# A change to a kernel

A Trainium2 kernel in raw Bass. Each change is traced through the code before it is run; then its result is given, and at the end why.

## The inputs

From the reference program:

~~~python
D_MODEL = 2048
BATCH = 1
SEQ = 256
DEPTH = 1
CHUNK = 64
EPS = 1e-6
N_MOD = 9
D_FF = 5632
SSD_D_INNER = 2048
SSD_HEAD_DIM = 64
SSD_HEADS = SSD_D_INNER // SSD_HEAD_DIM
SSD_GROUPS = 8
SSD_STATE = 128
SSD_CONV = 4
SSD_XBC = SSD_D_INNER + 2 * SSD_GROUPS * SSD_STATE
ATT_HEADS = 16
ATT_KV_HEADS = 4
ATT_HEAD_DIM = 128
ATT_WIDTH = ATT_HEADS * ATT_HEAD_DIM
ATT_KV_WIDTH = ATT_KV_HEADS * ATT_HEAD_DIM
IDX_HEADS = 16
IDX_HEAD_DIM = 64
TOPK_MAX = 256
Q_BLOCK = 128
ALIBI_MAX_BIAS = 8.0
N_BRANCH = 2
IN_SPLITS = (SSD_D_INNER, SSD_XBC, SSD_HEADS, ATT_WIDTH, ATT_KV_WIDTH, ATT_KV_WIDTH,
             IDX_HEADS * IDX_HEAD_DIM, IDX_HEAD_DIM, IDX_HEADS, N_BRANCH * D_MODEL)
D_IN_PROJ = sum(IN_SPLITS)
kernel_name = 'hybrid_ssd_dsa_macaron_block'
~~~

The reference program's inputs, by name, type and shape:

~~~text
x: float32 [1, 256, 2048]
c: float32 [1, 2048]
positions: int32 [1, 256]
w_ada: float32 [1, 2048, 18432]
b_ada: float32 [1, 18432]
norm_ffn1: float32 [1, 2048]
ffn1_w1: float32 [1, 2048, 5632]
ffn1_w3: float32 [1, 2048, 5632]
ffn1_w2: float32 [1, 5632, 2048]
norm_mix: float32 [1, 2048]
w_in: float32 [1, 2048, 14448]
ssd_conv_w: float32 [1, 4, 4096]
ssd_conv_b: float32 [1, 4096]
ssd_dt_bias: float32 [1, 32]
ssd_a_log: float32 [1, 32]
ssd_d: float32 [1, 32]
ssd_norm: float32 [1, 2048]
q_norm: float32 [1, 128]
k_norm: float32 [1, 128]
w_br_ssd: float32 [1, 2048, 2048]
w_br_att: float32 [1, 2048, 2048]
w_out: float32 [1, 2048, 2048]
norm_ffn2: float32 [1, 2048]
ffn2_w1: float32 [1, 2048, 5632]
ffn2_w3: float32 [1, 2048, 5632]
ffn2_w2: float32 [1, 5632, 2048]
~~~

## The kernel

This version passes the check below. Parts that the changes do not touch are left out, as marked.

~~~python
from contextlib import ExitStack
import numpy as np
import concourse.bass as bass
from concourse import mybir
F32 = mybir.dt.float32
F32R = mybir.dt.float32r
I32 = mybir.dt.int32
ALU = mybir.AluOpType
ACT = mybir.ActivationFunctionType
AX = mybir.AxisListType
P = 128
T = 256
HALF = T // P
D = 2048
KT = D // P
FF = 5632
NB = 512
FBLK = FF // NB
QB = D // NB
UNIT = 2 * NB
UPB = KT // 2
RAW = 4
SPLIT = 4
LAG = 3
WIDE = T + 32
SHIFT = slice(T, T + 2)
# ... lines 27 to 31 left out
ADA_DEEP = 8
# ... lines 33 to 35 left out
ADA_FIRST = 4
ADA_SHARE = (1, 4, 7)
N_SHARE = len(ADA_SHARE)
ADA_PEELED = (0, 2)
ADA_TRIP = 2
# ... lines 41 to 47 stand in the diff
ADA_MIX = ADA_FIRST + ADA_PEELED[0] + ADA_TRIP * (TRIPS[0] + 1)
ADA_MIXED = 3
ADA_MERGE = ADA_MIX + ADA_MIXED
# ... lines 51 to 73 left out
class At:
    def __init__(self, n0, per=0, trip=0):
        self.n0, self.per, self.trip = n0, per, trip
    def __add__(self, k):
        return At(self.n0 + k, self.per, self.trip)
    def slot(self, ring):
        assert self.per % ring == 0
        return self.n0 % ring
    def count(self, each=1, plus=0):
        n = self.n0 // each + plus
        if self.per == 0:
            return n
        assert self.per % each == 0
        return self.trip * (self.per // each) + n
def build(nc, x, c, positions, w_ada, b_ada, norm_ffn1, ffn1_w1, ffn1_w3, ffn1_w2, norm_mix, w_in,
# ... lines 89 to 93 left out
    def place(name, offset, shape, dt=F32):
        return nc.alloc_sbuf_tensor_at(name, [P, *shape], dt, offset=origin + offset)
# ... lines 96 to 99 left out
    KB = 1024
    raw = place("raw", region(RAW * UNIT * 4), [RAW, UNIT])
    w_hi = place("w_hi", region(SPLIT * UNIT * 4), [SPLIT, UNIT], F32R)
    w_lo = place("w_lo", region(SPLIT * UNIT * 4), [SPLIT, UNIT], F32R)
    xT_hi = place("xT_hi", region(KT * T * 4), [KT, T], F32R)
    xT_lo = place("xT_lo", region(KT * T * 4), [KT, T], F32R)
    xT_raw = place("xT_raw", base[0] - KT * T * 4, [KT, T])
# ... lines 107 to 113 left out
    modT = place("modT", region(144 * 4), [144])
# ... lines 115 to 156 left out
    at_temp = (base[0] + 2 * P - 1) // (2 * P) * (2 * P)
    ada_raw = place("ada_raw", at_temp, [ADA_RING, ADA_COLS])
# ... lines 159 to 165 stand in the diff
    aT_raw = place("aT_raw", at_temp + 68 * KB, [BANDS, UNIT // BANDS])
    aT2_hi = place("aT2_hi", at_temp + 56 * KB, [4, T], F32R)
# ... lines 168 to 186 left out
    oT_hi = place("oT_hi", at_temp + 52 * KB, [KT, T], F32R)
# ... lines 188 to 190 left out
    conv = place("conv", at_y + 9 * KB, [4, T])
# ... lines 192 to 219 left out
    gate_rows = place("gate_rows", at_temp + 53 * KB, [P])
    gate_mix = place("gate_mix", at_temp + 8 * KB, [QB, NB])
# ... lines 222 to 228 stand in the diff
    gate_dram = nc.dram_tensor("gate_rows", (3, KT, P), F32).ap()
    act_dram = nc.dram_tensor("act_bands", (P, BANDS, UNIT // BANDS), F32).ap()
# ... lines 231 to 234 left out
    psum = ctx.enter_context(nc.psum_tensor("psum", [P, 8, NB], F32))
# ... lines 236 to 240 left out
    unit_done = sem("unit_done")
# ... lines 242 to 263 left out
    staged = sem("staged")
    row_mean = sem("row_mean")
    row_ready = sem("row_ready")
# ... lines 267 to 273 left out
    xlo_ready = sem("xlo_ready")
    uhi_ready = sem("uhi_ready")
    ulo_ready = sem("ulo_ready")
    shift_hi = sem("shift_hi")
    shift_lo = sem("shift_lo")
    row_copied = sem("row_copied")
    plain_scaled = sem("plain_scaled")
    plain_shifted = sem("plain_shifted")
    silu_ready = sem("silu_ready")
    prod_ready = sem("prod_ready")
# ... lines 284 to 287 left out
    ahi_ready = sem("ahi_ready")
    alo_ready = sem("alo_ready")
    y_added = sem("y_added")
    y_zero = sem("y_zero")
    gate_turned = sem("gate_turned")
    gate_copied = sem("gate_copied")
# ... lines 294 to 373 left out
    FFN_UNITS = FBLK * 3 * UPB
# ... lines 375 to 379 left out
    MIX = FFN_UNITS
    FRONT = MIX + 2 * UPB
    FRONT_COLS = SSD_H + G0 - KI0
    FRONT_KT = KT // 2
# ... lines 384 to 387 left out
    end = [s + UPB for s in start]
    M0 = end[-1]
# ... lines 390 to 392 left out
    MEND = M1 + (QB - 1) * MBODY
# ... lines 394 to 398 left out
    att_start = [start[at_block["q"] + 2], start[at_block["q"] + 3], M0, M0 + UPB]
    att_slot = [att_start[a // 4] + 2 * (a % 4) for a in range(HEADS)]
    ffn_base = [0, MEND + UPB]
    Y_ADDS = [0, (FBLK - 1 + QB - 1) * QB]
    Y_MIX = (FBLK - 1) * QB
# ... lines 404 to 412 stand in the diff
    PIECES = SET_START[-1]
    LATE = (43, 8)
    def some(w, block, units):
        return [(w, block, u) for u in units]
    EARLY = (some("w3", 1, (0, 1)) + some("w1", 0, (0,)) + some("w1", 2, (0, 1)) + some("w1", 0, (1,))
# ... lines 418 to 434 left out
    ADDED = [(0, at_unit["w3", 1, 5], 4), (1, at_unit["w1", 2, 5], 4), (0, at_unit["w3", 1, 7], 4),
# ... lines 436 to 469 left out
    def early_source(n):
        w, block, u = EARLY[n]
        w1, w3, w2 = ffn_w[0]
# ... lines 473 to 477 left out
    MOVED_AT = 8
# ... lines 479 to 486 left out
    mod_cols = lambda chunk: slice(chunk * KT, (chunk + 1) * KT)
    def rows_cols(w, row, cols):
        return w[row:row + 2 * P, cols].rearrange("(k p) n -> p k n", p=P)
    def blocked(o):
        f, i = divmod(o.n0, FBLK)
        return BLOCKED_FROM[f] <= i < FBLK - 1
    def moves_before(o):
        return o - BLOCKED_FROM[0] if o < FBLK else BLOCKED[0] + o - FBLK - BLOCKED_FROM[1]
# ... lines 495 to 501 stand in the diff
    def ffn_sources(f, first, i):
# ... lines 503 to 509 stand in the diff
            return [rows_cols(w3, 2 * P * u, cols) for u in range(UPB)] + ffn_w2_sources(w2_rows)
        return ([rows_cols(w1, 2 * P * u, cols) for u in range(UPB)] + ffn_w2_sources(w2_rows)
                + [rows_cols(w3, 2 * P * u, cols) for u in range(UPB)])
    def ffn_w2_sources(w2_rows):
        return [rows_cols(w2_rows, 2 * P * k, slice(q * NB, (q + 1) * NB)) for q in range(QB) for k in range(2)]
    def closing_sources(f):
        w1, w3, w2 = ffn_w[f]
        cols = slice((FBLK - 1) * NB, FBLK * NB)
# ... lines 518 to 533 left out
    def ada_slot(m):
        first, merge, ffn2 = ADA_FIRST * KT, ADA_MERGE * KT, ADA_FFN2 * KT
# ... lines 536 to 543 left out
        before = landed + ((ffn2 - merge) // 2 if slot >= 2 else 0)
# ... lines 545 to 547 left out
        tile, count = SET_TILES[e]
# ... lines 549 to 557 left out
        return sum(1 for i in ADA_SHARE if i < m)
# ... lines 559 to 578 left out
    def mixed_step(n):
        if n in FRONT_UNITS:
# ... lines 581 to 588 stand in the diff
    as2 = lambda t: t.rearrange("p (k n) -> p k n", k=2)
    def by_tokens(t, half):
# ... lines 591 to 600 left out
    def _(sp):
# ... lines 602 to 606 left out
        def load_ada(m, source):
            slot, _, free = ada_slot(m)
# ... lines 609 to 616 left out
        for f in range(2):
# ... lines 618 to 649 left out
            for n in range(MIX, M0):
# ... lines 651 to 658 left out
                if n in FRONT_UNITS:
                    s = At(n).slot(RAW)
                    rows = slice((n - FRONT) * FRONT_KT * P, (n - FRONT + 1) * FRONT_KT * P)
                    dst = raw[:, s, 0:FRONT_KT * FRONT_COLS].rearrange("p (k n) -> p k n", k=FRONT_KT)
# ... lines 663 to 669 left out
                if mixed_step(n) and mixed_step(n)[1] is not None:
                    e, k, _ = mixed_step(n)
# ... lines 672 to 682 left out
            last = slice((QB - 1) * NB, QB * NB)
# ... lines 684 to 704 left out
    def _(pool):
# ... lines 706 to 735 left out
        def load_first(m):
# ... lines 737 to 749 left out
            for r, source in enumerate(sources):
                size = ADA_COLS // len(sources)
                dst = ada_row(slot)[:, r * size:(r + 1) * size].rearrange("p (c n) -> p c n", c=2)
# ... lines 753 to 817 left out
    def _(act):
# ... lines 819 to 824 left out
        row = 0
        for v, count in ((c, 16), (norm_ffn1, 16), (norm_mix, 16), (norm_ffn2, 16), (ssd_norm, 16),
                         (ssd_conv_b, 32), (q_norm, 1), (k_norm, 1)):
# ... lines 828 to 832 left out
        def cast_units(upto):
            while done[0] < upto:
                cast(At(done[0]))
                done[0] += 1
        def cast(n):
# ... lines 838 to 844 left out
            nc.scalar.activation(w_hi[:, n.slot(SPLIT), 0:size], raw[:, n.slot(RAW), 0:size], ACT.Copy).then_inc(hi_ready, 1)
        def small_loads():
            def spread(dst, src):
                act.dma_start(dst, src.rearrange("(o n) -> o n", o=1).broadcast_to((P, src.shape[0]))).then_inc(pos_in, 16)
# ... lines 849 to 857 left out
        def square(f, q):
# ... lines 859 to 863 left out
                                           accum_out=ssum[:, half, q:q + 1])
# ... lines 865 to 871 stand in the diff
                for k in range(2):
# ... lines 873 to 880 stand in the diff
            for q in range(QB):
                square(0, q)
            act.wait_ge(rstd_ready, 1)
            for half in range(HALF):
                nc.scalar.activation(y[:, half, :], h[:, half, :], ACT.Copy, scale=rstd[:, half:half + 1]).then_inc(xn_ready, 1)
            for j in range(UPB):
                stage(0, j)
            cast_units(2)
            rows_of_set(0)
            cast_units(SPLIT)
        def gate_copy(k):
# ... lines 892 to 899 stand in the diff
                    col = mod_cols((0, 3, 6)[f]).start + 2 * j + k
# ... lines 901 to 907 stand in the diff
                if j >= 2:
                    act.wait_ge(xlo_ready, j - 1)
                for k in range(2):
                    col = 2 * j + k
                    ins = nc.scalar.activation(norm_tmp[:, j % 2, k, :], xT_raw[:, col, :], ACT.Identity,
# ... lines 913 to 915 left out
                nc.scalar.activation(xT_hi[:, 2 * j:2 * j + 2, :], norm_tmp[:, j % 2], ACT.Copy).then_inc(xhi_ready, 1)
        def keep(i):
            act.wait_ge(unit_done, KEPT_TO[i] + 1)
            nc.scalar.activation(kept(i), psum[:, 4:4 + HALF, :], ACT.Copy).then_inc(part_kept, 1)
        def silu_kept(o, i):
            act.wait_ge(part_added, [a[0] for a in ADDED[2:]].index(i) + 3)
            act.wait_ge(prod_ready, o)
            nc.scalar.activation(silu_a[:], kept(i), ACT.Silu).then_inc(silu_ready, 1)
# ... lines 924 to 929 stand in the diff
            for half in range(HALF):
                ins = nc.scalar.activation(by_tokens(aT_hi, half), by_bands(half), ACT.Copy)
            ins.then_inc(ahi_ready, 1)
        def act_hi(o, bank=4, dst=aT_hi):
            act.wait_ge(act_turned, turns(o).count(plus=1))
            nc.scalar.activation(dst[:], psum[:, bank:bank + 2, :].rearrange("p b (k t) -> p (b k) t", k=2),
                                 ACT.Copy).then_inc(ahi_ready, 1)
        def early():
            for n in range(SPLIT, len(EARLY)):
# ... lines 939 to 947 left out
                if n - 3 == at_unit["w1", 0, 7]:
                    act.wait_ge(unit_done, n - 2)
# ... lines 950 to 953 left out
                if n - 3 == at_unit["w1", 1, 7]:
                    act.wait_ge(unit_done, n - 2)
# ... lines 956 to 959 left out
        def ffn(f):
            n0 = ffn_base[f]
            o0 = f * FBLK
# ... lines 963 to 979 stand in the diff
                        cast(n + u)
                    else:
                        cast_units(n.n0 + u + 1)
                    if u == MOVED_AT and blocked(o):
                        moved_hi(o, n)
                    if u == 7 and not blocked(o):
                        act_hi(o)
                    if u == UPB - 1 + LAG:
                        act.wait_ge(unit_done, (n + UPB).count())
# ... lines 989 to 998 left out
            for u in range(2 * UPB):
# ... lines 1000 to 1004 left out
                if u == UPB - 1 + LAG:
                    act.wait_ge(unit_done, n + UPB)
# ... lines 1007 to 1016 left out
        def close_tail(f, n):
            cast_units(n + 12)
            for q in range(QB):
                if q < QB - 1:
                    act.wait_ge(h_ready, (f - 1) * QB + q + 1)
# ... lines 1022 to 1038 stand in the diff
        def conv_in(b):
            act.wait_ge(unit_done, end[b])
# ... lines 1041 to 1047 left out
            if b == 0:
                act.wait_ge(plain_scaled, 1)
# ... lines 1050 to 1062 left out
            for k in range(4):
                ins = nc.scalar.activation(conv[:, k, :], psum[:, pair(b) + k // 2, (k % 2) * T:(k % 2 + 1) * T],
                                           ACT.Identity, scale=convT[:, 96 + channel + k:97 + channel + k],
                                           bias=vecT[:, 80 + channel + k:81 + channel + k])
            ins.then_inc(pair_read[b % 2], 1)
        def conv_silu(b):
            act.wait_ge(taps, 12 * (b + 1))
            i = WBLOCKS[b][1]
            dst = {"xs": conv, "b": bT, "c": cT}[kind[b]]
            first = 0 if kind[b] == "xs" else 4 * i
# ... lines 1073 to 1075 left out
        def xs_out(b):
# ... lines 1077 to 1079 left out
            for g in range(2):
                for half in range(HALF):
                    src = xs_raw[:].rearrange("p b (g k s c) -> p g s k b c", g=2, s=HALF, c=32)[:, g, half]
                    dst = xs[:, 2 * i + g, half, :].rearrange("p (k b c) -> p k b c", b=BANDS, c=32)
# ... lines 1084 to 1167 left out
        def probs_exp(a):
            act.wait_ge(logits_ready, a + 1)
            for half in range(HALF):
                ins = nc.scalar.activation(probs[:, a % 2, half, :], probs[:, a % 2, half, :], ACT.Exp,
                                           bias=row_max[:, a % 2, half:half + 1],
# ... lines 1173 to 1183 left out
        def gate_out(n, b, which):
# ... lines 1185 to 1187 left out
            dst = (sg0, sg1)[which]
# ... lines 1189 to 1293 left out
    def _(dve):
# ... lines 1295 to 1300 left out
        def sub_units(upto):
            while done[0] < upto:
                sub(At(done[0]))
                done[0] += 1
        def ada_add(m, k):
            slot, landed, _ = ada_slot(m)
# ... lines 1307 to 1319 left out
        def fold(e, which=range(ADA_COLS // FOLD_COLS)):
# ... lines 1321 to 1326 left out
            for c in which:
# ... lines 1328 to 1331 left out
                dst = where[:, c * blocks:(c + 1) * blocks] if e.per == 0 else where[:, 0, c * blocks:(c + 1) * blocks]
                nc.vector.tensor_reduce(dst, fold_tmp[:].rearrange("p (b r) -> p b r", r=FOLD), AX.X, ALU.add).then_inc(fold_step, 1)
        def mods_out(i, bank):
            e, last = BATCHES[i]
# ... lines 1336 to 1374 left out
        def ada_first(m):
# ... lines 1376 to 1378 left out
            acc, row = ada_acc[e % 2], ada_row(m % ADA_DEEP)
# ... lines 1380 to 1420 left out
        def lo(f, j):
# ... lines 1422 to 1432 left out
            ins.then_inc(xlo_ready, 1)
        def norm_first():
# ... lines 1435 to 1447 left out
            for n in range(done[0], SUM_LAST + 2):
                early_step(n)
# ... lines 1450 to 1472 stand in the diff
        def row_scale(f, j):
            if j == 0:
                dve.wait_ge(row_ready, f)
            dve.wait_ge(staged, UPB * f + j + 1)
            if j >= 2:
                dve.wait_ge(xlo_ready, UPB * f + j - 1)
# ... lines 1479 to 1514 stand in the diff
            dve.wait_ge(prod_ready, o.count(plus=1))
            for half in range(HALF):
                ins = nc.vector.transpose(act_blk[:].rearrange("p c (k s t) -> p s k c t", s=HALF, t=32)[:, half],
                                          act_tok[:, half, :].rearrange("p (k c t) -> p k c t", c=BANDS, t=32))
            ins.then_inc(act_blocked, 1)
        def moved_lo(o):
            dve.wait_ge(ahi_ready, o.count(plus=1))
            for half in range(HALF):
                ins = nc.vector.tensor_tensor(by_tokens(aT_lo, half), by_bands(half), by_tokens(aT_hi, half), ALU.subtract)
            ins.then_inc(alo_ready, 1)
        def act_lo(o, bank=4, hi=aT_hi, lo=aT_lo):
            dve.wait_ge(ahi_ready, o.count(plus=1))
            nc.vector.tensor_tensor(lo[:], psum[:, bank:bank + 2, :].rearrange("p b (k t) -> p (b k) t", k=2),
                                    hi[:], ALU.subtract).then_inc(alo_ready, 1)
        def y_add(o, q, n, banks=(6, 4, 6, 4)):
            bank = banks[q]
            dve.wait_ge(unit_done, n.count())
            if o.n0 in (0, Y_MIX, Y_ADDS[1]) or o.per:
                dve.wait_ge(y_zero, 1 if o.n0 < Y_MIX else 2 if o.n0 < Y_ADDS[1] else 3)
            if o.n0:
                dve.wait_ge(y_added, o.count())
            cols = slice(q * NB, (q + 1) * NB)
            nc.vector.tensor_tensor(y[:, :, cols], psum[:, bank:bank + HALF, :], y[:, :, cols], ALU.add).then_inc(y_added, 1)
        def add_kept(count):
            i, last, bank = ADDED[count]
# ... lines 1540 to 1567 left out
        def ffn(f):
            n0 = ffn_base[f]
            o0 = f * FBLK
            if f == 0:
                for n in range(done[0], len(EARLY)):
                    early_step(n)
            else:
# ... lines 1575 to 1589 stand in the diff
                        turn_bands(o + 1)
                    if u in (12, 14):
# ... lines 1592 to 1661 left out
        def close_all(k, n, adds, factor):
            gates_done[0] = k * (QB + 1)
            for q in range(2):
                gate_quarter(k, n, adds, q, factor)
                sub_units(n + 12 + q)
            gate_last(k, adds, factor)
# ... lines 1668 to 1685 stand in the diff
        def gate_step(k, q, factor):
            cols = slice(q * NB, (q + 1) * NB)
# ... lines 1688 to 1692 left out
        def gate_quarter(k, n, adds, q, factor):
# ... lines 1694 to 1698 left out
            dve.wait_ge(y_added, adds + q + 1)
            gate_step(k, q, factor).then_inc(h_ready, 1)
        def gate_last(k, adds, factor):
            dve.wait_ge(y_added, adds)
            gate_step(k, QB - 1, factor).then_inc(gated, 1)
            gates_done[0] += 1
        def close_quarter(k, n, adds, factor):
# ... lines 1706 to 1708 left out
            dve.wait_ge(unit_done, n + 2 * UPB)
# ... lines 1710 to 2068 left out
    def _(pe):
        def turn(dst, src, rows_=P):
            return nc.tensor.transpose(dst, src, ident[0:rows_, 0:rows_])
        def unit(n, hi, lo, kt, bank, first, last):
            pe.wait_ge(split_ready, n.count(plus=1))
            s = n.slot(SPLIT)
            for half in range(HALF):
                toks = slice(half * P, (half + 1) * P)
                for k in range(2):
                    whi, wlo = w_hi[:, s, k * NB:(k + 1) * NB], w_lo[:, s, k * NB:(k + 1) * NB]
                    o = psum[:, bank + half, :]
                    a, b = first and k == 0, last and k == 1
                    nc.tensor.matmul(o, hi[:, kt + k, toks], whi, start=a, stop=False)
                    nc.tensor.matmul(o, hi[:, kt + k, toks], wlo, start=False, stop=False)
                    ins = nc.tensor.matmul(o, lo[:, kt + k, toks], whi, start=False, stop=b)
            ins.then_inc(unit_done, 1)
        def sum_folds(i, bank):
            e, last = BATCHES[i]
# ... lines 2087 to 2094 left out
        def turn_act(o, bank=4):
# ... lines 2096 to 2104 left out
        def share(m):
            e = set_of(m)
            i = m - SET_START[e]
            first = m == min(a for a in ADA_SHARE if set_of(a) == e)
# ... lines 2109 to 2126 left out
        turn(psum[:, 0, 0:114], vecs[0:114, :], 114)
        turn(psum[:, 0, 128:256], convs[:])
# ... lines 2129 to 2135 stand in the diff
                               src[:, half, (2 * j + k) * P:(2 * j + k + 1) * P])
            ins.then_inc(xn_turned, 1)
        def sum_first(e):
            last = SET_START[e + 1]
            count = SET_TILES[e][1]
            pe.wait_ge(ada_used, last if e == SETS - 1 else ada_own(last))
# ... lines 2142 to 2153 left out
        for j in range(UPB):
            if j >= 2:
                pe.wait_ge(staged, j - 1)
# ... lines 2157 to 2162 left out
        def turn_h(f, j):
            pe.wait_ge(h_ready, (f - 1) * QB + j // 2 + 1)
# ... lines 2165 to 2182 stand in the diff
                ins = nc.tensor.matmul(psum[:, 4, half * P:(half + 1) * P], rstd[:, half:half + 1].broadcast_to((P, P)),
                                       ident[:], start=True, stop=True)
            ins.then_inc(row_ready, 1)
        def early():
            pe.wait_ge(staged, UPB)
            for n, (w, block, u) in enumerate(EARLY):
# ... lines 2189 to 2195 left out
                if n in TURN_AT:
                    o = TURN_AT.index(n)
                    if TURN_BANK[o] == 4:
                        pe.wait_ge(y_added, o * QB)
                    turn_act(At(o), TURN_BANK[o])
                first, last = early_ends(n)
# ... lines 2202 to 2216 left out
                if first and (w, block) in KEPT:
# ... lines 2218 to 2230 left out
                    if n == at_unit["w1", 2, 6]:
                        pe.wait_ge(y_added, 2)
                    if n == at_unit["w3", 2, 2]:
                        pe.wait_ge(y_added, 3)
# ... lines 2235 to 2242 left out
                unit(At(n), xT_hi, xT_lo, 2 * u, bank, first, last)
        def ffn(f):
            n0 = ffn_base[f]
            o0 = f * FBLK
# ... lines 2247 to 2258 stand in the diff
                for q in range(QB):
                    if q == 0:
                        pe.wait_ge(alo_ready, o.count(plus=1))
                    if q == 2:
                        pe.wait_ge(y_added, (adds + 1).count())
                        pe.wait_ge(silu_ready, o.count(plus=2))
                    if q == 3:
                        pe.wait_ge(prod_ready, o.count(plus=2))
                    for k in range(2):
                        unit(n + (UPB + 2 * q + k), aT_hi, aT_lo, 2 * k, SECOND_BANKS[q], k == 0, k == 1)
            def hidden(n, o, adds, after_second=False):
                pe.wait_ge(silu_ready, o.count(plus=1))
                if after_second:
                    pe.wait_ge(y_added, (adds + -2).count())
                for u in range(UPB):
                    if u == 5 and not blocked(o):
                        if adds.n0:
                            pe.wait_ge(y_added, adds.count())
# ... lines 2277 to 2311 left out
            for i, (block, q) in enumerate(CLOSING):
                last = block == FBLK - 1
# ... lines 2314 to 2321 left out
                if i == 2:
                    pe.wait_ge(alo_ready, o + 2)
                if q >= 2 and not last:
                    pe.wait_ge(y_added, adds + q - 1)
                for k in range(2):
                    if f == 0 and 10 <= 2 * i + k < 14:
                        if 2 * i + k == 10:
                            pe.wait_ge(gate_copied, 1)
# ... lines 2330 to 2334 left out
        def fm_unit(n, kt, bank, first, last):
            pe.wait_ge(split_ready, n + 1)
            s = n % SPLIT
            for j in range(4):
                o = psum[:, bank + j // 2, (j % 2) * T:(j % 2 + 1) * T]
                for k in range(2):
                    cols = slice(k * NB + j * P, k * NB + (j + 1) * P)
                    a, b = first and k == 0 and j % 2 == 0, last and k == 1
                    nc.tensor.matmul(o, w_hi[:, s, cols], xT_hi[:, kt + k, :], start=a, stop=False, skip_group_check=True)
# ... lines 2344 to 2350 stand in the diff
            for j in range(4):
                o = psum[:, PLAIN_BANKS[j], wide]
                for k in range(2):
# ... lines 2354 to 2360 stand in the diff
            pe.wait_ge(split_ready, n + 1)
            s = n % SPLIT
# ... lines 2363 to 2369 left out
            ins.then_inc(unit_done, 1)
        def turn_gate(chunk, bank):
            turn(psum[0:KT, bank, 0:P], modT[:, mod_cols(chunk)]).then_inc(gate_turned, 1)
        def plain(o, a, b, first=True, last=True):
# ... lines 2374 to 2453 left out
        def turn_merged(b, adds, bank):
            pe.wait_ge(merged, b.count(plus=1))
            pe.wait_ge(y_added, adds.count())
# ... lines 2457 to 2461 left out
        def out_quarter(n, q, adds):
            if q >= 2:
                pe.wait_ge(y_added, (adds + (q - 1)).count())
            bank = 6 if q % 2 == 0 else 4
            for k in range(2):
                unit(n + (2 * q + k), mT_hi, mT_lo, 2 * k, bank, k == 0, k == 1)
# ... lines 2468 to 2474 stand in the diff
                    if kind[b] == "q" and n in (end[b] + 5, end[b] + 7):
                        turn_q(b, WBLOCKS[b][1], (n - end[b] - 5) // 2)
# ... lines 2477 to 2490 left out
                if n in FRONT_UNITS:
                    front_unit(n)
                    continue
                b = max(i for i in range(NW) if start[i] <= n)
# ... lines 2495 to 2514 stand in the diff
                    pe.wait_ge(xlo_ready, UPB + u + 1)
                if kind[b] in ("b", "c", "xs", "qi"):
                    fm_unit(n, 2 * u, 2 * (b % 2), u == 0, u == UPB - 1)
                else:
                    unit(At(n), xT_hi, xT_lo, 2 * u, 2 * (b % 2), u == 0, u == UPB - 1)
# ... lines 2520 to 2526 left out
            with pe.Fori(0, QB - 2) as trip:
                m = At(M1, MBODY, trip)
                for part in range(5):
                    for u in range(UPB):
                        if part == 2:
                            if u == 0:
                                pe.wait_ge(m_lo, At(1, 1, trip).count())
                                pe.wait_ge(y_added, At(Y_MIX, QB, trip).count())
# ... lines 2535 to 2544 left out
            for i, (b, q) in enumerate(MIX_CLOSING):
                last = b == QB - 1
                hi, lo = (mT2_hi, mT2_lo) if last else (mT_hi, mT_lo)
                if i == 0:
                    pe.wait_ge(m_lo, QB - 1)
                    pe.wait_ge(y_added, adds)
# ... lines 2551 to 2553 left out
                if i == 2:
                    pe.wait_ge(m_lo, QB)
# ... lines 2556 to 2568 stand in the diff
                if part == 2:
                    pe.wait_ge(y_lo, GROUPS)
                if part == 3:
                    pe.wait_ge(o_lo, HEADS)
            hi, lo = ((xT_hi, xT_lo), (xT_hi, xT_lo), (yT_hi, yT_lo), (oT_hi, oT_lo))[part]
# ... lines 2574 to 2611 left out
~~~

## The check

Each version is built for the chip and then run in the instruction-level simulator with its race detector on. The run must end, and the outputs must be finite and agree with the reference within bounds. A version can fail by a data race, a semaphore race, a deadlock, NaN or inf, wrong values, a read of memory that it has not written, or a refusal by the build. The simulator fills memory that was never written with NaN and refuses most reads of bytes that still belong to an earlier tile. The race detector takes semaphore waits and drains, with what follows from them, as order. Queue order serves between TensorE's matmuls and transposes, except in the row-tile case below; on another engine it does not order a compute instruction's write after an earlier compute instruction's read, whatever the distance. It also counts as data races, when nothing orders them, two engines on one PSUM bank and 32-partition quadrant, reads included; two matmuls from different row tiles of one tiling mode into one bank and quadrant; and two Pool instructions in which different Q7 cores both read or both write the same 16 partitions, the cores being counted from each operand's start partition. A wait on an engine's compute instruction covers its earlier compute instructions. Most reads of SBUF or PSUM bytes last written under another tensor's name are refused, padding included.

## Change 1, to the kernel above

~~~diff
--- before.py
+++ after.py
@@ -41,7 +41,7 @@
 FOLD = 32
 FOLD_COLS = 256
 LOOP_FROM = (4, 2)
-BLOCKED_FROM = (4, 0)
+BLOCKED_FROM = (4, 1)
 BLOCKED = tuple(FBLK - 1 - o for o in BLOCKED_FROM)
 BANDS = P // 32
 TRIPS = tuple((FBLK - 1 - o) // 2 - 1 for o in LOOP_FROM)
@@ -159,7 +159,9 @@
     ada_more = place("ada_more", at_temp + 52 * KB, [ADA_DEEP - ADA_RING, ADA_COLS])
     ada_acc = [place("ada_acc0", at_temp + 16 * KB, [ADA_COLS]), place("ada_acc1", at_temp + 40 * KB, [ADA_COLS])]
     silu_a = place("silu_a", at_temp + 20 * KB, [HALF, NB])
+    silu_fm = place("silu_fm", at_temp + 20 * KB, [4, T])
     act_tok = place("act_tok", at_temp + 24 * KB, [HALF, NB])
+    act_fm = place("act_fm", at_temp + 24 * KB, [4, T])
     aT_hi = place("aT_hi", at_temp + 28 * KB, [4, T], F32R)
     aT_lo = place("aT_lo", at_temp + 32 * KB, [4, T], F32R)
     act_blk = place("act_blk", at_temp + 64 * KB, [BANDS, UNIT // BANDS])
@@ -222,7 +224,7 @@
     gates = (gate_ffn, gate_mix, gate_ffn)
     kept_far = place("kept_far", at_temp + 68 * KB, [4, HALF, NB])
     xu_hi = place("xu_hi", at_temp + 64 * KB, [KT, WIDE], F32R)
-    xu_lo = place("xu_lo", at_temp, [KT, WIDE], F32R)
+    xu_lo = (None, place("xu_lo1", at_temp, [KT, WIDE], F32R), place("xu_lo2", at_temp + 28 * KB, [KT, WIDE], F32R))
     row_sb = place("row_sb", at_temp + 82 * KB, [T])
     shift_sum = place("shift_sum", at_temp + 83 * KB, [4])
     kept_near = place("kept_near", at_temp + 44 * KB, [2, HALF, NB])
@@ -404,9 +406,7 @@
     ffn_w = [(ffn1_w1[0], ffn1_w3[0], ffn1_w2[0]), (ffn2_w1[0], ffn2_w3[0], ffn2_w2[0])]
     ffn_norm_col = [16, 48]
     FIRST = 3 * UPB
-    FIRST_ORDER = [(w, j) for j in range(UPB) for w in range(3)]
     FIRST_BANK = (0, 2, 6)
-    W1_DONE = FIRST - 2
     SET_TILES = ((0, 4), (4, 4), (8, 4), (12, 4))
     SET_START = (0, 16, 32, 48, 64)
     SETS = len(SET_TILES)
@@ -495,7 +495,7 @@
     def moves(o):
         return o + (moves_before(o.n0) - o.n0)
     def turns(o):
-        before = sum(1 for i in range(o.n0) if not blocked(At(i)))
+        before = sum(1 for i in range(o.n0) if not blocked(At(i)) and i != FBLK)
         return At(before) if blocked(o) else o + (before - o.n0)
     def span(start, size):
         return slice(start, start + size) if isinstance(start, int) else bass.ds(start, size)
@@ -503,7 +503,7 @@
         w1, w3, w2 = ffn_w[f]
         if first:
             cols = (slice(0, NB), slice(0, NB), slice(NB, 2 * NB))
-            return [rows_cols((w1, w3, w1)[w], 2 * P * j, cols[w]) for w, j in FIRST_ORDER]
+            return [rows_cols((w1, w3, w1)[w], 2 * P * j, cols[w]) for w in range(3) for j in range(UPB)]
         w2_rows = w2[span(i * NB, NB), :]
         cols = span((i + 1) * NB, NB)
         if isinstance(i, int) and i == 0:
@@ -581,8 +581,10 @@
             return None
         return MIXED_AT.get(n - MIX if n < FRONT else n - FRONT_END + 2 * UPB)
     BATCHES = ((ADA_FIRST, ADA_MIX), (ADA_MIX, ADA_FFN2), (ADA_FFN2, N_ADA))
-    def turn_bank(f, j):
-        return (0 if f == 2 else 2) + j % 2
+    def turn_bank(j):
+        return 2 + j % 2
+    def norm_base(f):
+        return (0, MIX, ffn_base[1])[f]
     def twice(cols):
         return cols.rearrange("p (k o) -> p k o", o=1).broadcast_to((P, KT, 2))
     SECOND_BANKS = (2, 0, 2, 4)
@@ -865,7 +867,7 @@
             ins.then_inc(squares, 1)
         def stage(f, j):
             act.wait_ge(xn_turned, UPB * f + j + 1)
-            bank = turn_bank(f, j)
+            bank = turn_bank(j)
             if f == 0:
                 ins = nc.scalar.activation(xT_raw[:, 2 * j:2 * j + 2, :], psum[:, bank, :].rearrange("p (k t) -> p k t", k=2), ACT.Copy)
             else:
@@ -873,8 +875,8 @@
                     ins = nc.scalar.activation(xT_raw[:, 2 * j + k, :], psum[:, bank, k * T:(k + 1) * T], ACT.Copy,
                                                scale=scale_col[:, 2 * j + k:2 * j + k + 1])
             ins.then_inc(staged, 1)
-        def plain_hi(j):
-            act.wait_ge(staged, UPB + j + 1)
+        def plain_hi(f, j):
+            act.wait_ge(staged, UPB * f + j + 1)
             nc.scalar.activation(xu_hi[:, 2 * j:2 * j + 2, 0:T], xT_raw[:, 2 * j:2 * j + 2, :], ACT.Copy).then_inc(uhi_ready, 1)
         def norm_first():
             act.wait_ge(x_in, 16)
@@ -892,8 +894,7 @@
             act.wait_ge(gate_turned, k + 1)
             nc.scalar.activation(gate_rows[0:KT, :], psum[0:KT, GATE_BANK[k], 0:P], ACT.Copy).then_inc(gate_copied, 1)
         def norm(f):
-            if f == 1:
-                cast_units(MIX + 7)
+            cast_units(norm_base(f) + 7)
             for j in range(UPB):
                 act.wait_ge(xm_ready, UPB * f + j + 1)
                 for k in range(2):
@@ -901,7 +902,7 @@
                     ins = nc.scalar.activation(xT_hi[:, 2 * j + k, :], norm_tmp[:, j % 2, k, :], ACT.Identity,
                                                bias=modT[:, col:col + 1])
                 ins.then_inc(xhi_ready, 1)
-                cast_units((0, MIX, ffn_base[1])[f] + j + (0, 7, 2)[f])
+                cast_units(norm_base(f) + j + 7)
         def rows_of_set(e):
             act.wait_ge(scale_ready, e + 1)
             for j in (2 * e, 2 * e + 1):
@@ -924,6 +925,13 @@
         def silu(o, bank=0):
             act.wait_ge(prod_ready, o.count()) if o.n0 else None
             nc.scalar.activation(silu_a[:], psum[:, bank:bank + HALF, :], ACT.Silu).then_inc(silu_ready, 1)
+        def silu_plain(o):
+            act.wait_ge(prod_ready, o)
+            act.wait_ge(xlo_ready, UPB * 3)
+            act.wait_ge(plain_scaled, 2)
+            for k in range(4):
+                ins = nc.scalar.activation(silu_fm[:, k, :], act_fm[:, k, :], ACT.Silu, bias=shift_sum[:, k:k + 1])
+            ins.then_inc(silu_ready, 1)
         def moved_hi(o, n):
             act.wait_ge(act_moved, moves(o).count(plus=1) * 16 * BANDS)
             act.wait_ge(unit_done, n.count())
@@ -963,17 +971,17 @@
             if f == 0:
                 early()
             else:
-                cast_units(n0 + W1_DONE + LAG)
-                act.wait_ge(unit_done, n0 + W1_DONE)
-                silu(At(o0))
+                cast_units(n0 + 2 * UPB + 2)
+                silu_plain(o0)
+                cast_units(n0 + 2 * UPB + 4)
+                act.wait_ge(prod_ready, o0 + 1)
+                nc.scalar.activation(aT_hi[:], act_fm[:], ACT.Copy).then_inc(ahi_ready, 1)
             def second(n, o):
                 for u in range(SECOND):
                     cast_units(n.n0 + u + 1)
                     if u == 4:
                         act.wait_ge(unit_done, n.n0)
                         silu(o + 1, FIRST_BANK[2])
-                    if u == MOVED_AT:
-                        moved_hi(o, n)
             def hidden(n, o):
                 for u in range(BLOCK):
                     if n.per:
@@ -1022,17 +1030,16 @@
                 square(f, q)
                 if f == 1 and q == QB - 1:
                     act.dma_start(h_dram, h[:]).then_inc(h_spilled, 16)
-                if f == 1 and q == QB - 1:
+                if q == QB - 1:
                     cast_units(n + 2 * UPB + SPLIT + 2)
                 if q == 0:
                     act.wait_ge(scale_ready, SETS + f)
-                if q == 0 and f == 1:
-                    nc.scalar.activation(xu_hi[:, :, SHIFT], twice(modT[:, mod_cols(3)]), ACT.Copy).then_inc(shift_hi, 1)
+                if q == 0:
+                    nc.scalar.activation(xu_hi[:, :, SHIFT], twice(modT[:, mod_cols(3 * f)]), ACT.Copy).then_inc(shift_hi, 1)
                 for j in (2 * q, 2 * q + 1):
-                    cast_units(n + min((15 if f == 1 and j >= 4 else 13) + j, 2 * UPB + SPLIT - (f == 2)))
+                    cast_units(n + min((15 if j >= 4 else 13) + j, 2 * UPB + SPLIT))
                     stage(f, j)
-                    if f == 1:
-                        plain_hi(j)
+                    plain_hi(f, j)
             cast_units(n + 2 * UPB + SPLIT)
         def pair(b):
             return 2 * (b % 2)
@@ -1450,23 +1457,24 @@
             mod_first(SETS - 1)
             for j in (UPB - 2, UPB - 1):
                 lo(0, j)
-        def plain_shift():
-            dve.wait_ge(shift_hi, 1)
-            nc.vector.tensor_tensor(xu_lo[:, :, SHIFT], twice(modT[:, mod_cols(3)]), xu_hi[:, :, SHIFT],
+        def plain_shift(f):
+            dve.wait_ge(shift_hi, f)
+            nc.vector.tensor_tensor(xu_lo[f][:, :, SHIFT], twice(modT[:, mod_cols(3 * f)]), xu_hi[:, :, SHIFT],
                                     ALU.subtract).then_inc(shift_lo, 1)
-        def plain_lo(j):
-            dve.wait_ge(uhi_ready, j + 1)
-            nc.vector.tensor_tensor(xu_lo[:, 2 * j:2 * j + 2, 0:T], xT_raw[:, 2 * j:2 * j + 2, :],
+        def plain_lo(f, j):
+            dve.wait_ge(uhi_ready, UPB * (f - 1) + j + 1)
+            nc.vector.tensor_tensor(xu_lo[f][:, 2 * j:2 * j + 2, 0:T], xT_raw[:, 2 * j:2 * j + 2, :],
                                     xu_hi[:, 2 * j:2 * j + 2, 0:T], ALU.subtract).then_inc(ulo_ready, 1)
-        def row_copy():
-            dve.wait_ge(row_ready, 1)
+        def row_copy(f):
+            dve.wait_ge(row_ready, f)
             nc.vector.tensor_copy(row_sb[:], psum[:, 4, 0:T]).then_inc(row_copied, 1)
-        def plain_scale():
-            dve.wait_ge(unit_done, end[0])
-            dve.wait_ge(row_copied, 1)
+        def plain_scale(f):
+            dve.wait_ge(unit_done, norm_base(f) + UPB)
+            dve.wait_ge(row_copied, f)
+            dst = conv if f == 1 else act_fm
             row = row_sb[:].rearrange("p (o t) -> p o t", o=1).broadcast_to((P, 2, T))
             for i, bank in enumerate((0, 6)):
-                nc.vector.tensor_tensor(conv[:, 2 * i:2 * i + 2, :], psum[:, bank:bank + 2, 0:T], row, ALU.mult)
+                nc.vector.tensor_tensor(dst[:, 2 * i:2 * i + 2, :], psum[:, bank:bank + 2, 0:T], row, ALU.mult)
                 ins = nc.vector.tensor_copy(shift_sum[:, 2 * i:2 * i + 2].rearrange("p (k o) -> p k o", o=1),
                                             psum[:, bank:bank + 2, T:T + 1])
             ins.then_inc(plain_scaled, 1)
@@ -1479,36 +1487,35 @@
             row = psum[:, 4, 0:T].rearrange("p (o t) -> p o t", o=1).broadcast_to((P, 2, T))
             nc.vector.tensor_tensor(norm_tmp[:, j % 2], xT_raw[:, 2 * j:2 * j + 2, :], row, ALU.mult).then_inc(xm_ready, 1)
         def norm(f):
-            first = (0, MIX, ffn_base[1])[f]
+            first = norm_base(f)
             sub_units(first + 1)
             sum_squares(f)
             dve.wait_ge(sums_ready, f + 1)
             nc.vector.tensor_scalar(rbase[:], row_sums[:], 1.0 / D, EPS, ALU.mult, ALU.add).then_inc(row_mean, 1)
-            if f == 1:
-                sub_units(first + 6)
-                plain_lo(UPB - 2)
-                plain_lo(UPB - 1)
-                sub_units(first + 7)
-                row_copy()
+            sub_units(first + 6)
+            plain_lo(f, UPB - 2)
+            plain_lo(f, UPB - 1)
+            sub_units(first + 7)
+            row_copy(f)
             row_scale(f, 0)
             row_scale(f, 1)
-            sub_units(first + 2)
             for j in range(UPB):
                 lo(f, j)
                 if j + 2 < UPB:
                     row_scale(f, j + 2)
+                sub_units(first + j + 7)
+                if j == 5:
+                    plain_scale(f)
                 if f == 1:
-                    sub_units(first + j + 7)
-                    if j == 5:
-                        plain_scale()
                     ada_mixed()
-                elif j + 1 < UPB:
-                    sub_units(first + j + 3)
+                else:
                     ada_peeled(1)
         def prod(o, n, bank=2):
             dve.wait_ge(unit_done, n.count())
             dve.wait_ge(silu_ready, o.count(plus=1))
-            if o.n0 and not blocked(o + -1):
+            if o.n0 == FBLK + 1:
+                dve.wait_ge(alo_ready, o.n0)
+            elif o.n0 and not blocked(o + -1):
                 dve.wait_ge(act_turned, turns(o).count())
             nc.vector.tensor_tensor(act_tok[:], silu_a[:], psum[:, bank:bank + HALF, :], ALU.mult).then_inc(prod_ready, 1)
         def turn_bands(o):
@@ -1575,15 +1582,15 @@
                 for u in range(FIRST):
                     sub_units(n0 + u + 1)
                     ada_peeled(f)
+                    if u == 2 * UPB + 2:
+                        prod(At(o0), At(n0 + 2 * UPB))
+                    if u == 2 * UPB + 5:
+                        dve.wait_ge(ahi_ready, o0 + 1)
+                        nc.vector.tensor_tensor(aT_lo[:], act_fm[:], aT_hi[:], ALU.subtract).then_inc(alo_ready, 1)
             def second(n, o, adds):
                 for u in range(SECOND):
                     sub_units(n.n0 + u + 1)
                     ada_peeled(f)
-                    if u == 2:
-                        prod(o, n)
-                        turn_bands(o)
-                    if u == MOVED_AT:
-                        moved_lo(o)
                     if u == 10:
                         prod(o + 1, n + UPB, 4)
                     if u == 11:
@@ -1668,18 +1675,18 @@
             sub_units(n + 15)
             gate_quarter(k, n, adds, 2, factor)
             sub_units(n + 16)
-            if k == 0:
-                plain_shift()
+            if k < 2:
+                plain_shift(k + 1)
                 for j in range(3):
-                    plain_lo(j)
-                sub_units(MIX + 2)
-                plain_lo(3)
-                sub_units(MIX + 3)
+                    plain_lo(k + 1, j)
+                sub_units(n + 18)
+                plain_lo(k + 1, 3)
+                sub_units(n + 19)
             close_quarter(k, n, adds, factor)
-            if k == 0:
-                plain_lo(4)
-                sub_units(MIX + 4)
-                plain_lo(5)
+            if k < 2:
+                plain_lo(k + 1, 4)
+                sub_units(n + 20)
+                plain_lo(k + 1, 5)
         gates_done = [0]
         def gate_of(k, q):
             return gates[k][:, q:q + 1, :].broadcast_to((P, HALF, NB))
@@ -2129,7 +2136,7 @@
         turn(psum[:, 0, 256:384], badas[:, 0, :])
         turn(psum[:, 0, 384:400], badas[0:16, 1, :], 16).then_inc(rows_turned, 1)
         def turn_x(f, j, src):
-            bank = turn_bank(f, j)
+            bank = turn_bank(j)
             for k in range(2):
                 for half in range(HALF):
                     ins = turn(psum[:, bank, k * T + half * P:k * T + (half + 1) * P],
@@ -2165,18 +2172,6 @@
             if j >= 2:
                 pe.wait_ge(staged, UPB * f + j - 1)
             turn_x(f, j, h)
-        def busy(f, count):
-            tile = aT_hi[:, 0:2, :] if f == 1 else oT_hi[:, KT // 2:KT // 2 + 2, :]
-            for _ in range(count):
-                nc.tensor.matmul(psum[:, 3, :], tile[:, 0, 0:P], tile.rearrange("p k t -> p (k t)"), start=True, stop=True)
-        def turn_end(f, first):
-            for j in range(first, UPB):
-                if j == UPB - 2:
-                    busy(f, 8)
-                turn_h(f, j)
-            busy(f, 9)
-            spread_row(f)
-            busy(f, 14)
         def spread_row(f):
             pe.wait_ge(rstd_ready, f + 1)
             for half in range(HALF):
@@ -2247,12 +2242,16 @@
             if f == 0:
                 early()
             else:
-                for u, (w, j) in enumerate(FIRST_ORDER):
-                    if u == 0:
-                        pe.wait_ge(staged, UPB * (2 * f + 1))
-                    if w == 0:
-                        pe.wait_ge(xlo_ready, UPB * 2 * f + j + 1)
-                    unit(At(n0 + u), xT_hi, xT_lo, 2 * j, FIRST_BANK[w], j == 0, j == UPB - 1)
+                plain_block(2)
+                for j in range(UPB):
+                    if j == 0:
+                        pe.wait_ge(staged, UPB * 3)
+                    pe.wait_ge(xlo_ready, UPB * 2 + j + 1)
+                    fm_unit(n0 + UPB + j, 2 * j, FIRST_BANK[1], j == 0, j == UPB - 1)
+                for j in range(UPB):
+                    if j == 0:
+                        pe.wait_ge(plain_scaled, 2)
+                    unit(At(n0 + 2 * UPB + j), xT_hi, xT_lo, 2 * j, FIRST_BANK[2], j == 0, j == UPB - 1)
             def second(n, o, adds):
                 for u in range(UPB):
                     unit(n + u, xT_hi, xT_lo, 2 * u, 4, u == 0, u == UPB - 1)
@@ -2344,7 +2343,21 @@
                     nc.tensor.matmul(o, w_hi[:, s, cols], xT_lo[:, kt + k, :], start=False, stop=False, skip_group_check=True)
                     ins = nc.tensor.matmul(o, w_lo[:, s, cols], xT_hi[:, kt + k, :], start=False, stop=b, skip_group_check=True)
             ins.then_inc(unit_done, 1)
-        def plain_unit(n, kt, first, last):
+        def plain_block(f):
+            for u in range(UPB):
+                if u == 0:
+                    pe.wait_ge(shift_lo, f)
+                    pe.wait_ge(y_added, (0, Y_MIX, Y_ADDS[1])[f] - 1)
+                if u < 2:
+                    turn_h(f, UPB - 4 + u)
+                if u == 3:
+                    turn_h(f, UPB - 2)
+                    turn_h(f, UPB - 1)
+                if u == 4:
+                    spread_row(f)
+                pe.wait_ge(ulo_ready, UPB * (f - 1) + u + 1)
+                plain_unit(f, norm_base(f) + u, 2 * u, u == 0, u == UPB - 1)
+        def plain_unit(f, n, kt, first, last):
             pe.wait_ge(split_ready, n + 1)
             s = n % SPLIT
             wide = slice(0, T + 2)
@@ -2354,7 +2367,7 @@
                     cols = slice(k * NB + j * P, k * NB + (j + 1) * P)
                     a, b = first and k == 0, last and k == 1
                     nc.tensor.matmul(o, w_hi[:, s, cols], xu_hi[:, kt + k, wide], start=a, stop=False)
-                    nc.tensor.matmul(o, w_hi[:, s, cols], xu_lo[:, kt + k, wide], start=False, stop=False)
+                    nc.tensor.matmul(o, w_hi[:, s, cols], xu_lo[f][:, kt + k, wide], start=False, stop=False)
                     ins = nc.tensor.matmul(o, w_lo[:, s, cols], xu_hi[:, kt + k, wide], start=False, stop=b)
             ins.then_inc(unit_done, 1)
         def front_unit(n):
@@ -2468,7 +2481,8 @@
         def free_pair(which, count):
             pe.wait_ge(pair_read[which], count.count())
         def mixer():
-            for n in range(MIX, M0):
+            plain_block(1)
+            for n in range(end[0], M0):
                 for b in range(NW):
                     if kind[b] == "k" and n == end[b] + 10:
                         turn_k(b)
@@ -2495,20 +2509,6 @@
                 u = n - start[b]
                 if b >= 2 and u == 0:
                     pe.wait_ge(pair_read[b % 2], b // 2)
-                if b == 0:
-                    if u == 0:
-                        pe.wait_ge(shift_lo, 1)
-                        pe.wait_ge(y_added, (FBLK - 1) * QB - 1)
-                    if u < 2:
-                        turn_h(1, UPB - 4 + u)
-                    if u == 3:
-                        turn_h(1, UPB - 2)
-                        turn_h(1, UPB - 1)
-                    if u == 4:
-                        spread_row(1)
-                    pe.wait_ge(ulo_ready, u + 1)
-                    plain_unit(n, 2 * u, u == 0, u == UPB - 1)
-                    continue
                 if b == 1:
                     if u == 0:
                         pe.wait_ge(staged, UPB * 2)
@@ -2556,13 +2556,14 @@
                 if q >= 2 and not last:
                     pe.wait_ge(y_added, adds + q - 1)
                 for k in range(2):
-                    if 10 <= 2 * i + k:
+                    if 10 <= 2 * i + k < 14:
+                        if 2 * i + k == 10:
+                            pe.wait_ge(gate_copied, 2)
                         turn_h(2, 2 * i + k - 10)
                     unit(At(n + 2 * i + k), hi, lo, 2 * k, CLOSING_BANK[q], k == 0 and not last, k == 1 and last)
                     if i == 1 and k == 0:
                         pe.wait_ge(mod_ready, ADA_FFN2)
                         turn_gate(5, GATE_BANK[1])
-            turn_end(2, 6)
         def merge_unit(n, part, u, reads):
             if u == 0:
                 free_pair(part % 2, reads)
~~~

### Trace

1. The diff, in order.
- `BLOCKED_FROM` (4, 1): `BLOCKED[1]` goes from 10 to 9, so block 0 of FFN 2 leaves the blocked route.
- New `silu_fm` at `at_temp + 20 KB` and `act_fm` at `at_temp + 24 KB`, both `[4, T]`.
- `xu_lo` becomes two tensors, at 0 and 28 KB. `FIRST_ORDER` and `W1_DONE` go; sources run w1, w3, next w1.
- `turns` skips `i == FBLK`; `turn_bank` is always 2 + j % 2; `norm_base` is added.
- ScalarE: `plain_hi(f, j)`, `norm` casts, new `silu_plain`, the FFN 2 prologue, `close_tail`.
- VectorE: the `plain_*` functions and `row_copy` take `f`; `plain_scale(2)` writes `act_fm`; `prod` has a new wait for `FBLK + 1`; the FFN 2 prologue calls `prod` and writes `aT_lo`; the close calls `plain_shift`/`plain_lo` for k = 0 and 1.
- TensorE: `busy`/`turn_end` go, `plain_block(f)` serves the mixer and FFN 2, w3 runs by `fm_unit` into banks 2 and 3, next w1 into 6 and 7. The closing waits `gate_copied` 2 and turns four column pairs.

2. Block numbering. FBLK = 5632/512 = 11. For o = 11, `divmod` gives f = 1, i = 0, and `1 <= 0` is false, so it is not blocked; o = 12..20 are, and o = 21 (i = 10) is not. `moves_before(12)` is `BLOCKED[0] + 12 - 11 - 1` = 6, the number of FFN 1 moves. This closes. Does `turns` stay consistent? Block 11 produces no `turn_act`, and `i != FBLK` removes it from the count, so `turns(21)` is unchanged from the case where block 11 was blocked.

3. Does the TensorE prologue meet a bank still in use? `plain_block(2)` turns into banks 2 and 3 under `staged`, spreads the row into bank 4, and `plain_unit` writes `PLAIN_BANKS`, whose definition is left out; `plain_scale` reads banks 0, 1, 6, 7. w3 then writes banks 2 and 3 after `pe.wait_ge(staged, UPB * 3)`, that is after the last turned pair was read. Next w1 writes 6 and 7 after `pe.wait_ge(plain_scaled, 2)`, whose increment sits on the last VectorE read of bank pair 6. A wait on an engine's compute instruction covers its earlier compute instructions, so both pairs are covered.

4. Can the prologue deadlock? Take n0 as unit 0.
- ScalarE `norm(2)` casts through 14 units, then `cast_units(n0 + 18)`, then `silu_plain(11)`. Casting unit 17 needs the split slot of unit 13, a w3 unit, which waits only on `xlo_ready`.
- `silu_plain` waits `prod_ready` 11 (all FFN 1 blocks), `xlo_ready` 24, and `plain_scaled` 2; VectorE gives these inside `norm(2)`, at j = 5 for the scale.
- VectorE at u = 18 runs `sub_units(n0 + 19)`, which needs the cast of unit 18; ScalarE issues it in `cast_units(n0 + 20)` after `silu_plain`, with unit 14 already able to finish. Then `prod(At(11), At(n0 + 16))` waits `unit_done` n0 + 16 and `silu_ready` 12.
- ScalarE waits `prod_ready` 12 and copies to `aT_hi`, raising `ahi_ready` to 12. VectorE at u = 21 first needs 22 subs, so casts 20 and 21, which ScalarE issues in `second` after the copy and without needing `alo_ready`.
- VectorE then waits `ahi_ready` 12 and gives `alo_ready` 12, which q = 0 of `second` wants.
No cycle appears in the printed lines.

5. Are the operations equal to the intended values? `fm_unit` leaves w3's product feature-major: bank 2 + j // 2, columns (j % 2) * T. Flattened over two banks this is `[4, T]`, the same order as `silu_fm`. The plain path gives W·x times the row plus the shift sum as the Silu bias, `bias=shift_sum[:, k:k + 1]`. The product is therefore already the transposed layout `aT_hi` wants, with no turn. The arithmetic is consistent. `fm_unit` starts the bank only for j even, k = 0; the second half of the bank overwrites on cleared bits, as the Trainium skill's PSUM page describes for a single `first_mm` per bank.

6. New names: who last wrote the bytes each read takes? `silu_a` is `[HALF, NB]`, 2 × 512 × 4 = 4096 bytes at `at_temp + 20 KB`; `silu_fm` is 4 × 256 × 4 = 4096 bytes at the same offset. They are the same bytes under two tensor names.
- Write: `nc.scalar.activation(silu_fm[:, k, :], act_fm[:, k, :], ACT.Silu, ...)`, k = 0..3, then `silu_ready` 12.
- Next read: `prod(At(o0), At(n0 + 2 * UPB))`, whose body is `nc.vector.tensor_tensor(act_tok[:], silu_a[:], psum[:, bank:bank + HALF, :], ALU.mult)`.
Could another write under `silu_a` come between? `prod` waits `silu_ready` `o.count(plus=1)` = 12, which is the `silu_plain` increment. The next `silu`, for o + 1, is in `second` at u == 4, after ScalarE has waited `prod_ready` 12, given by this very `prod`. So on every schedule all 4096 bytes were last written as `silu_fm`. The check refuses most reads of bytes last written under another tensor's name.

7. The second pair shows the same. `plain_scale(2)` writes `act_fm` and `silu_plain` reads `act_fm`, which agrees. `prod` then writes `act_tok`, at the same 24 KB offset and also 4096 bytes. After `prod_ready` 12, `nc.scalar.activation(aT_hi[:], act_fm[:], ACT.Copy)` reads those bytes as `act_fm`, last written as `act_tok`; the VectorE subtract into `aT_lo` does likewise. The ordering by semaphore is right, but the name is not.

8. Remaining places. `xu_lo2` is 16 × 288 × 4 = 18432 bytes, 28 to 46 KB, over `aT_hi`, `aT_lo`, `ada_acc1` and part of `kept_near`. Its reads by `plain_unit(2, ...)` come after writes under `xu_lo2` by `plain_lo`/`plain_shift`, waited on by `shift_lo` 2 and `ulo_ready` 8 + u + 1. `aT_hi` is overwritten only after `prod` waited `unit_done` n0 + 16, which lies past the plain units, so that reuse is ordered. Whether VectorE's late ada work touches 40 to 46 KB meanwhile rests on left-out lines (`ada_add`, `ada_first`), and is not judged. `act_fm` is written at j = 5 after FFN 1's readers of `act_tok` have long finished; the mixer's use of 24 to 28 KB is left out too.

9. Weighing. Steps 2 to 5 give sound numbering, banks, waits and layouts. Step 6 is met on every schedule: the first `prod` of FFN 2 reads `silu_a` over bytes that hold `silu_fm`. Step 7 is a second instance, met later. A race in the left-out ada lines is only possible. The forecast is a refused read of another tensor's bytes, at the first product of the second FFN.

Verdict before the run: it reads memory that it has not written, or goes out of bounds (chance of passing: 5 in 100).

### Result

The version read memory that it had not written, or went out of bounds.

~~~text
RuntimeError: Attempt to read data for sbuf tensor silu_a_107 (id: 64) accessed memory that's potentially conflicting with
  - silu_fm_108 (line 95, 
~~~

## Trying a fix

Steps 6 and 7 found this. The message names `silu_a_107` as the tensor read and `silu_fm_108` as the conflicting one, and is cut after `line 95`. Both pairs, `silu_a`/`silu_fm` and `act_tok`/`act_fm`, need one allocation each, with the `[4, T]` form as a view of it.

~~~diff
--- before.py
+++ after.py
@@ -160,7 +160,7 @@
     ada_acc = [place("ada_acc0", at_temp + 16 * KB, [ADA_COLS]), place("ada_acc1", at_temp + 40 * KB, [ADA_COLS])]
     silu_a = place("silu_a", at_temp + 20 * KB, [HALF, NB])
-    silu_fm = place("silu_fm", at_temp + 20 * KB, [4, T])
+    silu_fm = silu_a[:].rearrange("p h (k t) -> p (h k) t", k=2)
     act_tok = place("act_tok", at_temp + 24 * KB, [HALF, NB])
-    act_fm = place("act_fm", at_temp + 24 * KB, [4, T])
+    act_fm = act_tok[:].rearrange("p h (k t) -> p (h k) t", k=2)
     aT_hi = place("aT_hi", at_temp + 28 * KB, [4, T], F32R)
     aT_lo = place("aT_lo", at_temp + 32 * KB, [4, T], F32R)
~~~

Each view names the same 4096 bytes in the same order, since `HALF` rows of 512 split into four of `T` = 256, so every read in the prologue meets its own tensor's bytes. The semaphores already order those accesses and no space is added. The remaining risk is a second fault so far hidden: the move DMAs in left-out GpSimd lines, or left-out tensors under `xu_lo2` and `xu_hi`. That keeps the chance moderate. Chance of passing: 66 in 100.

The patched version passed the check.

The run confirms that one allocation per pair removes the refusal, with the waits untouched; nothing was run on a chip. Addresses, element order and instructions stay the same, so the patch only quiets the name check. It gives up no overlap and no part of the change. The `act_fm` hunk was not tested alone. The forecast's hidden faults, in GpSimd's moves or under `xu_lo2` and `xu_hi`, were guesses at left-out lines.

## Why change 1 failed

The rule that most reads of bytes last written under another tensor's name are refused comes from the check. Before the change, the printed `silu` and `silu_kept` wrote `silu_a` and `prod` read it under that same name; `act_tok` likewise had no second name in the printed FFN lines.

By the code a chip would read the intended values, ordered by `silu_ready`; only the checker objects. No chip run is shown.

The trace in hindsight. The forecast was right. Step 6 decided it.

Two slips in step 4, neither touching the outcome:
- A w3 unit "waits only on `xlo_ready`": `fm_unit` also has `pe.wait_ge(split_ready, n + 1)`, and the first w3 unit has `pe.wait_ge(staged, UPB * 3)`.
- "VectorE gives these inside `norm(2)`": `prod_ready` 11 comes from the products of FFN 1, before `norm(2)`.

Step 7's second instance, `act_fm` read after `act_tok` was written, was not reached before the repair; in the patched version `act_fm` is a view of `act_tok`. The pass with waits untouched settles step 4's deadlock doubt and step 8's `ada_acc1` doubt in the simulator. Parts of step 8 and the slot-reuse waits in step 4 rested on left-out lines.

To carry over. When a change gives existing bytes a second `place` name, follow each write to its next read and compare the names; correct semaphores do not satisfy a checker that tracks tensor names, while a rearranged view of one tensor does.
